# A change to a kernel

A Trainium2 kernel in raw Bass. Each change is traced through the code before it is run; then its result is given, and at the end why.

## The inputs

From the reference program:

~~~python
D_MODEL = 1024
BATCH = 1
SEQ = 512
DEPTH = 2
DEC_BATCH = 8
DEC_SEQ = 8
PAST_LEN = 4096
PAGE_SIZE = 128
N_META = 16
H_RET = 4
DK_RET = 128
DV_RET = 128
H_HGRN = 4
DK_HGRN = 128
DV_HGRN = 128
D_RET = H_RET * DV_RET
D_HGRN = H_HGRN * DV_HGRN
D_IN_AB = 2 * H_RET * DK_RET + 2 * D_RET + 2 * H_HGRN * DK_HGRN + 2 * D_HGRN
D_MIX_AB = D_RET + D_HGRN
RET_CHUNK = 128
HGRN_CHUNK = 16
ROPE_BASE = 10000.0
D_RNN = 1024
N_LRU_BLOCKS = 8
LRU_BLOCK = D_RNN // N_LRU_BLOCKS
CONV_W_LRU = 4
LRU_C = 8.0
D_FF = 2816
CONV_W_FFN = 3
LN_EPS = 1e-5
DEEPNORM_ALPHA = (2.0 * DEPTH) ** 0.25
DEEPNORM_BETA = (8.0 * DEPTH) ** -0.25
kernel_name = 'hybrid_retention_hgrn2_rglru_convffn_step'
~~~

The reference program's inputs, by name, type and shape:

~~~text
x_prompt: float32 [1, 512, 1024]
x_sample: float32 [8, 8, 1024]
state_ret: float32 [8, 4, 128, 128]
state_hgrn: float32 [8, 4, 128, 128]
state_rglru_h: float32 [8, 1024]
state_rglru_conv: float32 [8, 3, 1024]
state_ffn_conv: float32 [2, 8, 2, 2816]
meta_tokens: float32 [16, 1024]
w_in_ab: float32 [1024, 4096]
w_out_ab: float32 [1024, 1024]
hgrn_lb_logits: float32 [3, 512]
hgrn_norm_w: float32 [128]
w_in_c: float32 [1024, 2048]
conv_w_c: float32 [4, 1024]
conv_b_c: float32 [1024]
w_gate_a: float32 [8, 128, 128]
b_gate_a: float32 [1024]
w_gate_x: float32 [8, 128, 128]
b_gate_x: float32 [1024]
lru_lambda: float32 [1024]
w_out_c: float32 [1024, 1024]
ln_mix_g: float32 [2, 1024]
ln_mix_b: float32 [2, 1024]
ln_ffn_g: float32 [2, 1024]
ln_ffn_b: float32 [2, 1024]
w_ffn_up: float32 [2, 1024, 5632]
ffn_conv_w: float32 [2, 3, 2816]
ffn_conv_b: float32 [2, 2816]
w_ffn_down: float32 [2, 2816, 1024]
~~~

## The kernel

This version passes the check below. Parts that the changes do not touch are left out, as marked.

~~~python
from contextlib import ExitStack
import numpy as np
import concourse.bass as bass
from concourse import mybir
F32 = mybir.dt.float32
F32R = mybir.dt.float32r
BF16 = mybir.dt.bfloat16
I8 = mybir.dt.int8
ALU = mybir.AluOpType
ACT = mybir.ActivationFunctionType
P = 128
D = 1024
KT = D // P
META, SEQ, NB, NS = 16, 512, 8, 8
NP = META + SEQ
T = NP + NB * NS
HT = T // 2
BLK = NP // P
TAIL = T - BLK * P
TP = NP - BLK * P
# ... lines 21 to 31 left out
LU = CW - 1 + NP + NB * (NS + CW - 1)
FU = FW - 1 + NP + NB * (NS + FW - 1)
# ... lines 34 to 77 left out
H_STAGES = ([("begin", -15), ("diagonal", -12)] + [(f"level{i}", -14 + 3 * i) for i in range(1, 3)] + [("values", -7)]
            + [(f"level{i}", -14 + 3 * i) for i in range(3, 8)]
            + [("keys", 9), ("states", 12), ("output", 14), ("sample", 17), ("moment", 17), ("steps", 18), ("norm", 27)])
R_STAGES = [("rope_k", -22), ("rope_q", -15), ("keys", -9), ("scores", -8), ("kept", -7), ("values", -5), ("states", -3),
# ... lines 82 to 122 left out
INDEX = {place: n for n, place in enumerate(STREAM)}
PLACES = [(u, i) for u, i in STREAM if u not in IN_X]
PLACE_OF = {place: n for n, place in enumerate(PLACES)}
PAIRS = [u for u in range(U_ALL) if kind_of(u) in ("a", "p")]
PER_LAYER = len(PAIRS) // 2
PER_GROUP = PER_LAYER // (len(GROUPS) - 1)
RAWS = 4
def second(u):
    return kind_of(u) in ("b", "q")
def transfers(u, i):
    return 1 if single(u) or second(u) else 2
def made(u, i=0):
    return INDEX[u, i] - 1
LOADED = {}
for _n, (_u, _i) in enumerate(STREAM):
    _before = STREAM[_n - RAWS] if _n >= RAWS else None
    LOADED[_u, _i] = (LOADED[_before] if _before else 0) + (16 * transfers(_u, _i) if _n >= 2 else 0)
def slot(u, i=0):
    return PLACE_OF[u, i] % SLOTS
def unit_tiles(u):
    for base in (U_FFN0, U_FFN1):
        if base <= u < base + N_FFN and FFN[u - base][0] == "d":
            return GROUPS[FFN[u - base][2]]
    return KT
def layout(names):
    at, out = 0, {}
    for name, w in names:
        out[name] = (at, w)
        at += w
    return out, at
# ... lines 153 to 159 stand in the diff
    ("ln_mix_g", 2 * KT), ("ln_mix_b", 2 * KT), ("ln_ffn_g", 2 * KT), ("ln_ffn_b", 2 * KT),
    ("conv_w_c", CW * KT), ("conv_b_c", KT), ("b_gate_a", KT), ("b_gate_x", KT), ("lru_lambda", KT),
    ("ffn_conv_w", 2 * FW * FT), ("ffn_conv_b", 2 * FT), ("lb", 3 * HEADS), ("norm_w", 1),
    ("h0", KT * NB), ("lconv0", KT * NB * (CW - 1)), ("fconv0", 2 * FT * NB * (FW - 1)),
])
SMALL, NSMALL = layout([
    ("h_p", KT), ("h_s", KT * NB), ("lc_p", KT * (CW - 1)), ("lc_s", KT * NB * (CW - 1)),
    ("fc_p", 2 * FT * (FW - 1)), ("fc_s", 2 * FT * NB * (FW - 1)),
])
PLACE = [0, 2, 1, 3]
EVEN, ODD = 0, 2 * P
def token_order():
    i = np.arange(P)
    return np.concatenate([i, 2 * P + i, 2 * P - 1 - i, 4 * P - 1 - i, np.arange(BLK * P, T)])
def constants():
    c = np.zeros((P, NCONST), np.float32)
    def put(name, a):
        at, w = CONST[name]
        c[:a.shape[0], at:at + w] = a
    put("ident", np.eye(P))
    put("mean_d", np.full((P, P), 1.0 / D))
    put("mean_h", np.full((P, P), 1.0 / P))
    half = P // 2
    inv = np.float32(10000.0) ** (-np.arange(half, dtype=np.float32) / np.float32(half))
    pos = np.concatenate([np.arange(NP), np.tile(PAST + np.arange(NS), NB)]).astype(np.float32)[token_order()]
    ang = (pos[None, :] * inv[:, None]).astype(np.float32).astype(np.float64)
    put("cos", np.concatenate([np.cos(ang), np.cos(ang)]))
    put("sin", np.concatenate([-np.sin(ang), np.sin(ang)]))
    gamma = 1.0 - 2.0 ** (-5.0 - np.arange(HEADS))
    i = np.arange(P)
    tail = np.arange(TAIL)
    seq = np.where(tail < TP, 0, 1 + (tail - TP) // NS)
    off = np.where(tail < TP, tail, (tail - TP) % NS)
    length = np.where(tail < TP, TP, NS)
    scale = P ** -0.5
    dm, wq, wk, dec = [], [], [], []
    for g in gamma:
        full = np.where(i[None, :] >= i[:, None], g ** np.maximum(i[None, :] - i[:, None], 0.0), 0.0) * scale
        part = np.zeros((P, TAIL))
        ok = (seq[None, :] == seq[:, None]) & (off[None, :] >= off[:, None])
        part[:TAIL] = np.where(ok, g ** np.maximum(off[None, :] - off[:, None], 0.0), 0.0) * scale
        dm += [full, full[::-1, ::-1], part]
        wq.append(np.tile(np.concatenate([g ** (i + 1.0), g ** (P - i * 1.0), g ** (off + 1.0)]), (P, 1)))
        col = np.zeros((P, 3))
        col[:, 0] = g ** (P - 1.0 - i) * scale
        col[:, 1] = g ** (i * 1.0) * scale
        col[:TAIL, 2] = g ** (length - 1.0 - off) * scale
        wk.append(col)
        dec.append(np.tile([g ** float(P), g ** float(TP), g ** float(NS)], (P, 1)))
    put("dmask", np.concatenate(dm, 1))
    put("wq", np.concatenate(wq, 1))
# ... lines 211 to 216 stand in the diff
    i = np.arange(P)
    out = [(i[None, :] == i[:, None])]
    for sz in LEVELS:
        pair, right = i // (2 * sz), i // sz % 2 == 1
        for keys, queries in ((right, i[~right]), (~right, i[right])):
            out += 2 * [keys[:, None] & (pair[:, None] == pair[queries][None, :])]
    return np.concatenate(out, 1).astype(np.int8)
NMASK = P + len(LEVELS) * 2 * P
G_AT = [0]
for _n in [T // 2, T // 4, T // 8, NP // 16, BLK * P // 32, BLK * P // 64, BLK * P // P]:
    G_AT.append(G_AT[-1] + _n)
def trunk(nc, xT, xP, weights, gates, params, consts, tables, s_ret, s_hgrn, yT, ret_out, hgrn_out, small_out):
    with ExitStack() as ctx:
        def sb(name, shape, dt=F32):
            return ctx.enter_context(nc.sbuf_tensor(name, shape, dt))
        def sem(name):
            return ctx.enter_context(nc.semaphore(name))
        raw = sb("raw", [P, RAWS, KT * P])
        whi = sb("whi", [P, SLOTS, KT * P], F32R)
        wlo = sb("wlo", [P, SLOTS, KT * P], F32R)
        xhi = sb("xhi", [P, KT, T], F32R)
        xlo = sb("xlo", [P, KT, T], F32R)
        hhi = sb("hhi", [P, KT, T], F32R)
        hlo = sb("hlo", [P, KT, T], F32R)
        at_stage = schedule()
        Y = sb("Y", [P, KT, T])
        scratch_at = nc.sbuf_base
        S = sb("S", [P, 13, SCRW])
        CH = sb("CH", [P, NCONST - NKEPT])
# ... lines 246 to 252 stand in the diff
        kT, VX = KV[:, 0:BLK + 1, :], KV[:, BLK + 1:, :]
        Sc = S[:, 11:13, :].rearrange("p a b -> p (a b)")[:, 0:(BLK + 2) * P].rearrange("p (a b) -> p a b", a=BLK + 2)
        C = sb("C", [P, NKEPT])
        W = sb("W", [P, NPARAM])
        small = KV[:].rearrange("p a b -> p (a b)")[:, 0:NSMALL]
        lbc = sb("lbc", [P, 8 * HEADS])
        lbl = sb("lbl", [P, 3 * HEADS])[:]
        lam = sb("lam", [P, 7 * KT])
        GW = S0[:].rearrange("p a b c -> p (a b c)")
        PS = ctx.enter_context(nc.psum_tensor("PS", [P, 8, 512], F32))
# ... lines 263 to 269 stand in the diff
            at, w = CONST[name]
            if at >= NKEPT:
                return CH[0:rows, at - NKEPT + a:at - NKEPT + (w if b is None else b)]
            return C[0:rows, at + a:at + (w if b is None else b)]
        def par(name, i, n=1):
            at, _ = PARAM[name]
            return W[:, at + i:at + i + n]
        def out_small(name, i, n):
            at, _ = SMALL[name]
            return small[:, at + i:at + i + n]
        def halves(row):
            return row.rearrange("p (a b) -> p a b", a=2)
        def batches(row, b=NB):
            return row.rearrange("p (b s) -> p b s", b=b)
        w_raw = [sem(f"weights_loaded{i}") for i in range(RAWS)]
        w_first = [[sem(f"weights{i}_half{j}_loaded") for j in range(2)] for i in range(2)]
        w_first_hi, w_first_lo = sem("first_weights_hi"), sem("first_weights_lo")
        w_hi, w_lo = sem("weights_hi"), sem("weights_lo")
        full = [sem("acc0_full"), sem("acc1_full")]
        free = [sem("acc0_free"), sem("acc1_free")]
        loaded, lb_loaded, tables_loaded, consts_loaded = (
            sem("parameters_loaded"), sem("bounds_loaded"), sem("tables_loaded"), sem("constants_loaded"))
        gw_loaded = sem("gate_weights_loaded")
        x_loaded = [sem(f"x{i}_loaded") for i in range(KT)]
        x_hi, x_lo = sem("x_hi_ready"), sem("x_lo_ready")
        vt_sb, vt_ps, v_ok = sem("values_in_sbuf"), sem("values_turned_in_psum"), sem("values_ready")
        st_in = [sem("even_states_loaded"), sem("odd_states_loaded")]
        st_out, st_new = sem("states_stored"), sem("states_stepped")
        act_s, dve_s, pool_s = sem("act_step"), sem("dve_step"), sem("pool_step")
        lb_a, lb_d = sem("bound_act"), sem("bound_dve")
        cleared = sem("scores_cleared")
        kw_ok = sem("kq_ready")
        kt_ps, kt_ok = sem("keys_turned_in_psum"), sem("keys_turned")
# ... lines 303 to 308 stand in the diff
            sem("o_rstd_ready"), sem("o_mixed"), sem("mixed_hi"), sem("mixed_lo"))
        u_sb, conv, gel, hmul, h_hi, h_lo = (sem("u_in_sbuf"), sem("conv_done"), sem("gelu_done"), sem("h_ready"),
                                             sem("h_hi_ready"), sem("h_lo_ready"))
        sq_ok, sums, ln_ps, var, ln_r, ln_c, ln_x = (
            sem("y_squared"), sem("y_sums_ready"), sem("ln_moments_in_psum"), sem("ln_var_ready"),
            sem("ln_rstd_ready"), sem("ln_centred"), sem("ln_output"))
        mu_copied, r_copied, pool_row = sem("ln_mean_copied"), sem("ln_root_copied"), sem("ln_row_by_gpsimd")
        last_row = sem("last_row_by_vector")
        x_back = sem("last_rows_of_x_taken")
        opened, half_sums, last_sums = sem("opening_tile_first_half_full"), sem("second_half_summed"), sem("last_half_tile_summed")
        first_half, y_half, mu_sq = sem("last_tile_first_half_full"), sem("last_tile_half_added"), sem("ln_mean_squared")
        pads = sem("pads_ready")
        w_sums = [sem(f"weight_sums_of_group{i}") for i in range(2 * (len(GROUPS) - 1))]
        h_made = sem("h_of_pair_made")
        prod, p_kept, t_made, c_done = (
            sem("pair_products_done"), sem("pair_products_kept"), sem("pair_sum_made"), sem("pair_rows_made"))
        xt_sum, xt_hi, xt_lo = sem("input_sums_made"), sem("input_sums_hi"), sem("input_sums_lo")
        tapped = sem("first_tap_done")
        r_hi, r_lo = sem("recurrent_rows_hi"), sem("recurrent_rows_lo")
        xc_ok = sem("xc_ready")
        la, aa, w2, mult, hsc = sem("log_a_ready"), sem("a_ready"), sem("one_minus_a2_ready"), sem("sqrt_ready"), sem("h_scanned")
        gate_ps, gate_sb = sem("gates_in_psum"), sem("gates_in_sbuf")
        lam_a, half_b = sem("lambda_exp"), sem("half_biases_ready")
        y_out = sem("outputs_stored")
        block = ctx.enter_context(nc.Block())
        def steps(eng, chain):
            count = {}
            def done(ins, signal=None, value=None):
                s = chain if signal is None else signal
                count[id(s)] = count.get(id(s), 0) + 1
                ins.then_inc(s, 1)
                eng.wait_ge(s, value or count[id(s)])
# ... lines 341 to 355 left out
        def place_used(eng, place):
            if place < 0:
                return
            u, i = PLACES[place]
# ... lines 360 to 383 left out
        def span(half, at=0):
            w = (T - at) // 2
            return slice(at + half * w, at + half * w + w)
        R_F, R_HQ, R_HG = 0, 1, 2
        R_K, R_KS, R_Q, R_QS, R_RG = 3, 4, 5, 6, 7
        KL, QR, G, HAT, HO, HSQ, VT, RAT, RO, RSQ, KK = range(11)
# ... lines 390 to 412 left out
        def q_state(n, a, b):
            return s(KL if odd(a) else QR, a, b) if is_h(n) else Y[:, R_QS, a:b]
# ... lines 415 to 484 left out
        def _(pool):
            def load_states(n):
                src = (s_hgrn if is_h(n) else s_ret)[:, n // 2, :, :].rearrange("b d v -> d b v")
                pool.dma_start(S0[:, n % 2, :, :], src).then_inc(st_in[n % 2], 16)
            def store_states(n):
                pool.wait_ge(st_new, n + 1)
                dst = hgrn_out if is_h(n) else ret_out
                pool.dma_start(dst[1:1 + NB, n // 2, :, :].rearrange("b d v -> d b v"),
                               S0[:, n % 2, :, :]).then_inc(st_out, 16)
# ... lines 494 to 496 left out
            def sum_step(group, step):
# ... lines 498 to 501 left out
                to, source, add = SUM_STEPS[step]
# ... lines 503 to 505 left out
                if step:
                    pool.wait_ge(w_sums[group], 16 * step)
# ... lines 508 to 545 left out
            for ln in range(3):
# ... lines 547 to 564 left out
                if ln:
                    for step in range(len(SUM_STEPS)):
                        sum_step(1 + ln, step)
# ... lines 568 to 580 left out
        def _(pe):
# ... lines 582 to 585 left out
            def gemm(u, hi, lo, k_ready=None, k0=0, both=False, side=None, per=1):
                n = unit_tiles(u)
                for k in range(n):
# ... lines 589 to 591 left out
                    for i in range(2 if both else 1):
# ... lines 593 to 601 left out
                        for half in range(2):
                            t = span(half, off(u + i))
                            mm = products(a[:, half, 0:wid(u + i)], high(u + i)[:, cols], low(u + i)[:, cols],
                                          hi[:, k, t], lo[:, k, t], k == 0, k == n - 1)
                        if k == n - 1:
                            mm.then_inc(full[(u + i) % 2], 1)
                    if side:
                        side(u, k)
                        if both:
                            side(u + 1, k)
            def half_product(u, half, k, hi, lo, signal=None, third=None, norm=None):
# ... lines 613 to 621 left out
                    pe.wait_ge(y_half, 8 * third + 3 + u % 2)
                dst = acc_of(u)[:, half, 0:wid(u)] if third is None else PS[:, 5 + 2 * (u % 2), 0:wid(u)]
                t = span(half, off(u))
                mm = products(dst, high(u)[:, cols], low(u)[:, cols],
                              hi[:, k, t], lo[:, k, t], k == 0, k == n - 1)
                if k == n - 1 and half:
                    mm.then_inc(full[u % 2], 1)
                elif k == n - 1 and signal is not None:
                    mm.then_inc(signal, 1)
            def last_tiles(u, ln):
                n = unit_tiles(u)
                for half in range(2):
                    for i in range(4):
                        for k in range(n):
                            half_product(u + i, half, k, hhi, hlo, first_half, ln if i > 1 else None)
                            if half and i == 0 and k == n // 2:
                                moments_of_first_half(ln)
                            if half and i == 3 and k == n - 2 and ln == 3:
                                moments_of_second_half(ln, False)
                if ln == 3:
                    moments_of_second_half(ln, True)
            def first_tiles(u, ln):
                for half in range(2):
                    lags = LAGS if half == 0 else [0, 0]
                    for step in range(KT + max(lags)):
                        if step < KT:
                            pe.wait_ge(x_lo, KT * (1 + 2 * ln + half) + step + 1)
# ... lines 649 to 657 stand in the diff
                            half_product(u + 2, half, k, xhi, xlo, norm=ln)
            def blocks():
                return [(b * P, P if b < BLK else TAIL) for b in range(BLK + 1)]
            def turn_keys(n):
                if is_h(n):
                    pe.wait_ge(z_ok, 8 * (n // 2) + 8)
                    pe.wait_ge(at_ok, score_count(n + 1))
                else:
                    pe.wait_ge(kw_ok, n // 2 + 1)
                if n:
                    pe.wait_ge(rstd, n)
                for a, w in blocks():
                    mm = pe.transpose(SC[0:w, a:a + P], keys_row(n, a, a + w), const("ident"))
                mm.then_inc(kt_ps, 1)
            def turn_values(n):
                if n == 0:
                    pe.wait_ge(consts_loaded, 32)
                pe.wait_ge(vt_sb, n + 1)
                pe.wait_ge(at_ok, score_count(n) + 1)
                for a, w in blocks():
                    mm = pe.transpose(OT[0:w, a:a + P], s(VT, a, a + w), const("ident"))
                mm.then_inc(vt_ps, 1)
            def diagonal(n):
                pe.wait_ge(z_ok, 8 * (n // 2) + 1)
                if n:
                    pe.wait_ge(st_new, n)
                for a, w in blocks():
                    mm = pe.matmul(OT[0:w, a:a + w], keys_row(n, a, a + w), Y[:, R_HQ, a:a + w], start=True, stop=True)
                mm.then_inc(sc_ps, 1)
            def level(n, i):
                sz = LEVELS[i - 1]
                pe.wait_ge(kk_ok, len(LEVELS) * (n // 2) + i)
                if i == 1 and n:
                    pe.wait_ge(rstd, n)
                bank, within = PS[:, 4 + i % 2, :], [[2 * sz, P // (2 * sz)], [1, sz]]
                for c in range(BLK // 2):
                    queries = in_two(s(KL, ODD + c * P), s(QR, EVEN + c * P + sz), within)
                    out = bank[:, 0:2 * P].rearrange("p (e c w) -> p e c w", e=2, c=BLK // 2)[:, :, c, :]
                    mm = pe.matmul(out, s(KK, c * P, c * P + P), queries, start=True, stop=True)
                a, w = BLK * P, level_width(sz) - BLK * P
                if w:
                    mm = pe.matmul(bank[0:w, 2 * P:2 * P + w // 2], s(KL, a, a + w), right_half(QR, sz, a, a + w),
                                   start=True, stop=True)
                mm.then_inc(sc_ps, 1)
            def retention_scores(n):
                pe.wait_ge(st_new, n)
                for a, w in blocks():
                    mm = pe.matmul(OT[0:w, a:a + w], Y[:, R_K, a:a + w], Y[:, R_Q, a:a + w], start=True, stop=True)
                mm.then_inc(sc_ps, 1)
            def steps_of_states(n):
                v = V[:, n % 2, :, :]
                pe.wait_ge(v_ok, n + 1)
                pe.wait_ge(at_ok, score_count(n + 1))
                pe.wait_ge(kt_ok, n + 1)
                for b in range(BLK + 1):
# ... lines 713 to 718 stand in the diff
                for b in range(BLK):
                    a = PLACE[b] * P
                    mm = pe.matmul(OT[:, a:a + P], v[:, PLACE[b], :], s(at, a, a + P), start=True, stop=(b == 0))
                    if b == 1:
                        pe.wait_ge(sc_ok, n + 1)
                    if b:
# ... lines 725 to 734 stand in the diff
                if is_h(n):
                    pe.wait_ge(o_sq, n + 1)
                pe.wait_ge(vx_ok, n + 1)
                for c in range(2):
                    mm = pe.matmul(OT[:, 512 * c:512 * c + 512], kT[0:TAIL, BLK, :],
                                   VX[0:TAIL, 4 * c:4 * c + 4, :].rearrange("p b v -> p (b v)"), start=True, stop=True)
                mm.then_inc(dx_ps, 1)
            def mean_of(row):
                for half in range(2):
                    mm = pe.matmul(PS[:, 4 + half, 0:HT], const("mean_h"), s(row, half * HT, half * HT + HT),
                                   start=True, stop=True)
                mm.then_inc(st_ps, 1)
            def head_side(u, k):
                for name, n in at_stage.get((u, k), []):
                    if name == "diagonal":
                        diagonal(n)
                    elif name.startswith("level"):
                        level(n, int(name[5:]))
                    elif name == "keys":
                        turn_keys(n)
                    elif name == "scores":
                        retention_scores(n)
                    elif name == "values":
                        turn_values(n)
                    elif name == "states":
                        steps_of_states(n)
# ... lines 761 to 770 left out
            def moments_of_first_half(ln):
                pe.wait_ge(sums, ln + 1)
                for i in range(2):
                    mm = pe.matmul(PS[:, 4 + 2 * i, 0:wid_ln(ln)], const("mean_d"), s(Z0 + i)[:, span(0, off_ln(ln))],
                                   start=True, stop=True)
                mm.then_inc(ln_ps, 1)
            def moments_of_second_half(ln, last):
                w, cols = wid_ln(ln), span(1, off_ln(ln))
                squares = SQ_BANK[ln][1]
                if ln < 3:
                    pe.wait_ge(last_sums, 2 * ln + 1 + last)
                    mm = pe.matmul(PS[:, squares if last else 5, 0:w], const("mean_d"), s(Z0 + last)[:, cols],
                                   start=True, stop=True)
                    if last:
                        mm.then_inc(ln_ps, 1)
                    return
                if not last:
                    pe.wait_ge(half_sums, 6 * ln + 5)
                    pe.matmul(PS[:, 5, 0:w], const("mean_d"), s(Z0)[:, cols], start=True, stop=False)
                    return
                pe.wait_ge(half_sums, 6 * ln + 6)
                pe.matmul(PS[:, squares, 0:w], const("mean_d"), s(Z1)[:, cols], start=True, stop=False)
                pe.wait_ge(y_half, 8 * ln + 8)
                pe.matmul(PS[:, 5, 0:w], const("mean_d"), Y[:, KT - 1, cols], start=False, stop=True)
                pe.wait_ge(sq_ok, (KT + 4) * ln + KT + 4)
                pe.matmul(PS[:, squares, 0:w], const("mean_d"), s(T1)[:, cols], start=False, stop=True).then_inc(ln_ps, 1)
            def pair_of_tiles(ua):
# ... lines 798 to 809 left out
                for i, (moving, bank) in enumerate(order):
# ... lines 811 to 819 left out
                    place, which = pair_place(ua, i)
                    if i % 2 == 0:
                        weights_ready(pe, *place)
                    for k in range(half):
                        cols = slice(k * P, k * P + P)
                        h, lo = moving(k)
                        mm = products(PS[:, bank, 0:w], high(*place)[:, which][:, cols], low(*place)[:, which][:, cols], h, lo,
                                      k == 0 and i < 4, k == half - 1, i >= 4)
                        if i == PRODUCTS - 1 and k < 2:
                            mm.then_inc(full[(ua + k) % 2], 1)
                    mm.then_inc(prod, 1)
# ... lines 831 to 848 left out
            for _ in range(4):
                pe.matmul(PS[:, 7, 0:HT], s(HAT, 0, P), s(HAT, 0, HT), start=True, stop=True)
            gemm(0, xhi, xlo, x_lo, 0, both=True, side=head_side)
            for u in range(2, U_OUTAB):
                gemm(u, xhi, xlo, side=head_side)
            gemm(U_OUTAB, hhi, hlo, mix_lo, 0, both=True, side=head_side)
# ... lines 855 to 858 left out
            def gates(m):
# ... lines 860 to 862 left out
                for g in range(2):
                    if m:
                        pe.wait_ge(gate_sb, 2 * m - 1 + g)
                    for half in range(2):
                        mm = pe.matmul(PS[:, 4 + 2 * g + half, 0:HT], GW[:, g * D + m * P:g * D + m * P + P],
                                       Y[:, m, half * HT:half * HT + HT], start=True, stop=True)
                    mm.then_inc(gate_ps, 1)
# ... lines 870 to 881 left out
        def _(act):
# ... lines 883 to 885 left out
            def weights_hi(u, i=0):
# ... lines 887 to 895 left out
                act.activation(high(u, i)[:, 0:n], raw_of(u, i), ACT.Copy).then_inc(w_hi, 1)
            def first_hi(i, j):
# ... lines 898 to 900 left out
                act.activation(whi[:, i, cols], raw[:, i, cols], ACT.Copy).then_inc(w_first_hi, 1)
            def evac_head(n, part):
# ... lines 903 to 908 left out
                if part == 2:
                    if n:
                        act.wait_ge(vt_ps, n)
                    done(act.activation(halves(s(VT)), a[:, :, 0:HT], ACT.Copy), vt_sb)
                    act.sem_inc(f, 1)
                elif is_h(n):
                    if part == 0:
                        done(act.activation(halves(Y[:, R_F, :]), a[:, :, 0:HT], ACT.Tanh, scale=0.5), f, u // 2 + 1)
                    elif part == 1:
                        done(act.activation(halves(Y[:, R_HQ, :]), a[:, :, 0:HT], ACT.Copy), f, u // 2 + 1)
# ... lines 919 to 922 left out
                else:
                    row, swapped = [(R_K, R_KS), (R_Q, R_QS)][part]
                    h = P // 2
                    done(act.activation(halves(Y[0:h, swapped, :]), a[h:P, :, 0:HT], ACT.Copy))
                    done(act.activation(halves(Y[h:P, swapped, :]), a[0:h, :, 0:HT], ACT.Copy))
                    done(act.activation(halves(Y[:, row, :]), a[:, :, 0:HT], ACT.Copy), f, u // 2 + 1)
            def values(n):
                act.wait_ge(vt_ps, n + 1)
                done(act.activation(V[:, n % 2, 0:BLK, :], OT[:, 0:BLK * P].rearrange("p (b d) -> p b d", b=BLK), ACT.Copy))
                done(act.activation(V[0:TAIL, n % 2, BLK, :], OT[0:TAIL, BLK * P:BLK * P + P], ACT.Copy), v_ok)
            def keys(n):
                act.wait_ge(kt_ps, n + 1)
                src = SC[:, 0:BLK * P].rearrange("p (b d) -> p b d", b=BLK)
                tail = SC[0:TAIL, BLK * P:BLK * P + P]
                if is_h(n):
                    done(act.activation(kT[:, 0:BLK, :], src, ACT.Copy))
                    done(act.activation(kT[0:TAIL, BLK, :], tail, ACT.Copy), kt_ok)
                else:
                    h = n // 2
                    for e in range(2):
                        done(act.activation(kT[:, 2 * e:2 * e + 2, :], src[:, 2 * e:2 * e + 2, :], ACT.Identity,
                                            scale=const("wk", 3 * h + e, 3 * h + e + 1)))
                    done(act.activation(kT[0:TAIL, BLK, :], tail, ACT.Identity,
                                        scale=const("wk", 3 * h + 2, 3 * h + 3, TAIL)), kt_ok)
            def pack_keys(n, i):
# ... lines 948 to 950 left out
                done(act.activation(in_two(s(KK), s(KK, sz), within), in_two(s(KL, EVEN), s(QR, ODD + sz), within),
                                    ACT.Copy), kk_ok)
            def output(n):
                act.wait_ge(o_ps, n + 1)
                done(act.activation(s(o_row(n)), OT[:, 0:T], ACT.Copy), o_sb)
                if is_h(n):
                    done(act.activation(s(HSQ), OT[:, 0:T], ACT.Square), o_sq)
            def centred(n):
                act.wait_ge(cen, n // 2 + 1)
                done(act.activation(s(RSQ), s(RO), ACT.Square), o_sq)
            def root(n):
                act.preload_act_table_set("natural_log_exp_and_others")
                act.wait_ge(st_ps, moment_count(n + 1))
                row = s(sq_row(n))
                done(act.activation(halves(row), PS[:, 4:6, 0:HT], ACT.Ln, bias=const("eps")))
                done(act.activation(row, row, ACT.Exp, scale=-0.5), rstd)
                act.preload_act_table_set("silu_and_others")
            def mixed(n):
                act.wait_ge(mixn, n + 1)
                done(act.activation(hhi[:, n, :], s(sq_row(n)), ACT.Copy), mix_hi)
            def head_side(u, k):
                for name, n in at_stage.get((u, k), []):
                    if name == "keys":
                        keys(n)
                    elif name == "begin":
                        pack_keys(n, 1)
                    elif name.startswith("level") and int(name[5:]) < len(LEVELS):
# ... lines 978 to 983 stand in the diff
                        centred(n)
                    elif name == "moment":
                        root(n)
                    elif name == "norm":
                        mixed(n)
            def squares(u, m):
                act.wait_ge(free[u % 2], u // 2 + 1)
                done(act.activation(s(T0 + m % 2, off(u)), Y[:, m, off(u):], ACT.Square), sq_ok)
            def layer_norm(ln, u):
                which, layer = ("ffn" if ln % 2 else "mix"), ln // 2
                w, at = wid_ln(ln), off_ln(ln)
                def square(m, half):
                    act.wait_ge(y_half, 8 * ln + 4 * half + (m - KT + 4) + 1)
                    if half and m >= KT - 2:
                        act.wait_ge(half_sums, 6 * ln + 2 * (m - KT + 3))
                    done(act.activation(s(T0 + m % 2)[:, span(half, at)], Y[:, m, span(half, at)], ACT.Square), sq_ok)
                def mean(half):
                    act.wait_ge(ln_ps, 2 * ln + half + 1)
                    done(act.activation(s(T1)[:, span(half, at)], PS[:, 4 + half, 0:w], ACT.Square), mu_sq)
                    if ln == 3 and half:
                        act.activation(s(MU)[:, span(half, at)], PS[:, 4 + half, 0:w], ACT.Copy).then_inc(mu_copied, 1)
                def root(half):
                    act.wait_ge(var, 2 * ln + half + 1)
                    v = s(T1)[:, span(half, at)]
                    done(act.activation(v, v, ACT.Ln, bias=const("eps")))
                    done(act.activation(PS[:, SQ_BANK[ln][half], 0:w], v, ACT.Exp, scale=-0.5), ln_r)
                    if ln == 3 and half:
                        act.activation(s(RSTD)[:, span(half, at)], v, ACT.Exp, scale=-0.5).then_inc(r_copied, 1)
                def shifted(half, i):
# ... lines 1013 to 1021 left out
                    if ln < 3:
                        if half == 0 and first + n > KT - 4:
                            slot_used(act, u + 2 if first + n > KT - 2 else u + 1)
                        act.activation(xhi[:, first:first + n, span(half, at)], Y[:, first:first + n, span(half, at)],
                                       ACT.Copy).then_inc(x_hi, 1)
# ... lines 1027 to 1061 left out
            def ffn(layer):
# ... lines 1063 to 1065 left out
                def history(j):
                    jj = layer * FT + j
                    act.wait_ge(conv, jj - 1)
                    tail = S[:, j % 2, FW - 1 + NP:FU].rearrange("p (b s) -> p b s", b=NB)
                    hist = par("fconv0", jj * NB * (FW - 1), NB * (FW - 1))
                    done(act.activation(tail[:, :, 0:FW - 1], batches(hist), ACT.Copy))
                def first_tap(j):
# ... lines 1073 to 1075 left out
                    tail = r[:, FW - 1 + NP:FU].rearrange("p (b s) -> p b s", b=NB)
                    done(act.activation(out_small("fc_p", jj * (FW - 1), FW - 1), r[:, NP:NP + FW - 1], ACT.Copy))
                    done(act.activation(batches(out_small("fc_s", jj * NB * (FW - 1), NB * (FW - 1))),
                                        tail[:, :, NS:], ACT.Copy))
# ... lines 1080 to 1087 left out
                def keep_product(n, i):
# ... lines 1089 to 1091 left out
                    done(act.activation(columns_of(PAIR_ROWS[kind][row], w)[:, c, :], PS[:, BANKS[kind][bank], 0:w],
                                        ACT.Copy), p_kept)
                def high_of_h(j, first):
                    act.wait_ge(h_made, layer * (FT - SINGLE) + j - SINGLE + 1)
                    done(act.activation(hhi[:, j - first, at:], s(4 + j % 2, at), ACT.Copy), h_hi)
# ... lines 1097 to 1130 left out
                def input_sums_hi(k):
# ... lines 1132 to 1134 left out
                    for r in range(2):
                        act.wait_ge(xt_sum, KT * layer + 2 * k + r + 1)
                        act.activation(XT[:, 2 * r:2 * r + 2, 0, k, 0:w], columns_of((KEPT, MORE)[r], w),
                                       ACT.Copy).then_inc(xt_hi, 1)
                for i, (kind, j, g, first) in enumerate(FFN):
# ... lines 1140 to 1151 left out
                    if kind == "u":
# ... lines 1153 to 1156 left out
                        tail = r[:, FW - 1 + NP:FU].rearrange("p (b s) -> p b s", b=NB)
                        smp = a[:, 1, NP - mid:wid(u)].rearrange("p (b s) -> p b s", b=NB)
                        hist = par("fconv0", jj * NB * (FW - 1), NB * (FW - 1))
                        done(act.activation(tail[:, :, 0:FW - 1], batches(hist), ACT.Copy))
# ... lines 1161 to 1164 left out
                        done(act.activation(r[:, FW - 1 + at:FW - 1 + mid], a[:, 0, 0:wid(u)], ACT.Copy))
                        wait_full(u)
                        done(act.activation(tail[:, :, FW - 1:], smp, ACT.Copy))
                        done(act.activation(r[:, FW - 1 + mid:FW - 1 + NP], a[:, 1, 0:NP - mid], ACT.Copy), u_sb,
                             layer * (FT + KT) + j + 1)
                        act.sem_inc(free[u % 2], 1)
                        done(act.activation(out_small("fc_p", jj * (FW - 1), FW - 1), r[:, NP:NP + FW - 1], ACT.Copy))
                        done(act.activation(batches(out_small("fc_s", jj * NB * (FW - 1), NB * (FW - 1))),
                                            tail[:, :, NS:], ACT.Copy))
                    elif kind == "v":
# ... lines 1175 to 1178 left out
                        done(act.activation(hhi[:, j - first, at:], s(4 + j % 2, at), ACT.Copy), h_hi)
# ... lines 1180 to 1186 left out
            def split_x(k):
                act.wait_ge(x_loaded[k], 16)
                done(act.activation(xhi[:, k, :], Y[:, k, :], ACT.Copy), x_hi)
# ... lines 1190 to 1231 left out
            def branch(u, m):
# ... lines 1233 to 1237 left out
                tail = r[:, n + NP:LU].rearrange("p (b s) -> p b s", b=NB)
                smp = a[:, 1, NP - HT:HT].rearrange("p (b s) -> p b s", b=NB)
                done(act.activation(tail[:, :, 0:n], batches(par("lconv0", m * NB * n, NB * n)), ACT.Copy))
# ... lines 1241 to 1244 left out
                done(act.activation(r[:, n:n + HT], a[:, 0, 0:HT], ACT.Copy))
                wait_full(u)
                done(act.activation(tail[:, :, n:], smp, ACT.Copy))
                done(act.activation(r[:, n + HT:n + NP], a[:, 1, 0:NP - HT], ACT.Copy), u_sb, FT + m + 1)
                act.sem_inc(free[u % 2], 1)
                done(act.activation(out_small("lc_p", m * n, n), r[:, NP:NP + n], ACT.Copy))
                done(act.activation(batches(out_small("lc_s", m * NB * n, NB * n)), tail[:, :, NS:], ACT.Copy))
            def gates_of(m):
                if m >= 2:
                    act.wait_ge(hsc, m // 2)
                for g in range(2):
                    act.wait_ge(gate_ps, 2 * m + g + 1)
                    done(act.activation(halves(pair((RP, IP)[g], m % 2)), PS[:, 4 + 2 * g:6 + 2 * g, 0:HT], ACT.Tanh,
# ... lines 1258 to 1271 left out
            def mix_high(p):
                act.wait_ge(hmul, p + 1)
                done(act.activation(hhi[:, 2 * p:2 * p + 2, DEAD:], by_row(GEL)[:, :, DEAD:], ACT.Copy), r_hi)
# ... lines 1275 to 1304 left out
        def _(dve):
# ... lines 1306 to 1334 left out
            def kept(n, i):
                if i == 0:
# ... lines 1337 to 1339 left out
                    src, m, w = OT, M[:, 0:P], P
# ... lines 1341 to 1346 left out
                src = PS[:, 4 + i % 2, :]
# ... lines 1348 to 1372 left out
            def rope(n, row, swapped, out):
                free_of(PARTS * n + (0 if row == R_K else 1))
                r, w = Y[:, row, :], Y[:, swapped, :]
                done(tt(r, r, const("cos"), ALU.mult))
                done(tt(w, w, const("sin"), ALU.mult))
                done(tt(r, r, w, ALU.add), out)
            def rope_q(n):
                h = n // 2
                rope(n, R_Q, R_QS, None)
                w = const("wq", h * (2 * P + TAIL), (h + 1) * (2 * P + TAIL))
# ... lines 1383 to 1385 left out
            def decay(n, b):
# ... lines 1387 to 1390 left out
                return const("rdec", 3 * h + b // BLK, 3 * h + b // BLK + 1)
            def sample_decay(n, b):
# ... lines 1393 to 1395 left out
                return const("rdec", 3 * h + 2, 3 * h + 3)
            def values_by_sample(n):
# ... lines 1398 to 1401 left out
                done(tt(VX[0:TAIL, :, :],
                        V[0:TAIL, n % 2, BLK, :].rearrange("p (n v) -> p n v", n=1).broadcast_to([TAIL, NB, P]),
                        const("batch", rows=TAIL).rearrange("p (n v) -> p n v", v=1).broadcast_to([TAIL, NB, P]),
                        ALU.mult), vx_ok)
            def states(n):
# ... lines 1407 to 1409 left out
                done(dve.tensor_copy(Sc[:, 1, :], SC[:, 0:P]))
                for b in range(1, BLK):
                    a = PLACE[b] * P
                    done(stt(Sc[:, b + 1, :], Sc[:, b, :], decay(n, b), SC[:, a:a + P], ALU.mult, ALU.add))
                done(stt(Sc[:, BLK + 1, :], Sc[:, BLK, :], decay(n, BLK), SC[:, BLK * P:BLK * P + P],
                         ALU.mult, ALU.add), sc_ok)
            def centred(n):
                dve.wait_ge(st_ps, moment_count(n) + 1)
                done(tt(halves(s(RO)), halves(s(RO)), PS[:, 4:6, 0:HT], ALU.subtract), cen)
# ... lines 1419 to 1440 left out
            def sample_states(n):
                dve.wait_ge(dx_ps, n + 1)
                for b in range(NB):
                    done(stt(S0[:, n % 2, b, :], S0[:, n % 2, b, :], sample_decay(n, b),
                             OT[:, b * P:b * P + P], ALU.mult, ALU.add), st_new if b == NB - 1 else None)
            def keep_retention(n):
                h = n // 2
                dve.wait_ge(sc_ps, score_count(n + 1))
                c = const("dmask", h * (2 * P + TAIL), (h + 1) * (2 * P + TAIL))
                a = BLK * P
                done(tt(by_place(s(RAT, 0, a)), by_place(OT[:, 0:a]), by_place_of(c[:, 0:2 * P]), ALU.mult))
                done(tt(S[0:TAIL, RAT, a:T], OT[0:TAIL, a:T], c[0:TAIL, 2 * P:], ALU.mult), at_ok)
            def head_side(u, k):
                for name, n in at_stage.get((u, k), []):
# ... lines 1455 to 1469 left out
                    elif name == "states":
                        states(n)
# ... lines 1472 to 1513 left out
            def layer_norm(u, ln, from_x):
                which, layer = ("ffn" if ln % 2 else "mix"), ln // 2
                w, at = wid_ln(ln), off_ln(ln)
                def add_half(i, half):
# ... lines 1518 to 1523 left out
                    a = PS[:, 1 + 2 * i, 0:w] if i > 1 else acc[(u + i) % 2][:, half, 0:w]
# ... lines 1525 to 1545 left out
                def variance(half):
                    dve.wait_ge(mu_sq, 2 * ln + half + 1)
                    v = s(T1)[:, span(half, at)]
                    done(tt(v, PS[:, SQ_BANK[ln][half], 0:w], v, ALU.subtract), var)
                def rows_of(half):
                    return LAST_ROWS if ln == 3 and half else NORM_ROWS[half]
                def over_rows(bank, n):
                    return PS[:, bank:bank + 1, 0:w].broadcast_to([P, n, w])
# ... lines 1554 to 1560 left out
                def scaled(half, i):
# ... lines 1562 to 1568 left out
                    for m in range(first, first + n):
                        y = Y[:, m, span(half, at)]
                        done(stt(y, y, par(f"ln_{which}_g", layer * KT + m), PS[:, SQ_BANK[ln][half], 0:w], ALU.mult, ALU.mult),
# ... lines 1572 to 1616 left out
            def ffn(layer):
# ... lines 1618 to 1638 left out
                def pair_rows(n, j, i):
# ... lines 1640 to 1644 left out
                    b, c, e = (PS[:, BANKS[kind][q], 0:w] for q in (1, 2, 3))
                    of_u = kind == "a"
                    cuts = [slice(0, NP - mid), slice(NP - mid, w)] if of_u else [slice(0, w)]
                    def rows(j, half):
# ... lines 1649 to 1653 left out
                        return [r[:, FW - 1 + mid:FW - 1 + NP],
                                r[:, FW - 1 + NP:FU].rearrange("p (b s) -> p b s", b=NB)[:, :, FW - 1:]]
# ... lines 1656 to 1674 left out
                def gated_row(j):
                    dve.wait_ge(gel, layer * FT + j + 1)
                    y, ht = S[:, 2 + j % 2, :], S[:, 4 + j % 2, :]
                    done(tt(ht[:, at:NP], ht[:, at:NP], y[:, at:NP], ALU.mult))
                    yt = y[:, NP + FW - 1:FU].rearrange("p (b s) -> p b s", b=NB)[:, :, 0:NS]
                    done(tt(batches(ht[:, NP:T]), batches(ht[:, NP:T]), yt, ALU.mult), h_made)
# ... lines 1681 to 1726 left out
                for i, (kind, j, g, first) in enumerate(FFN):
# ... lines 1728 to 1743 left out
                    elif kind == "v":
# ... lines 1745 to 1753 left out
                        done(tt(ht[:, mid:NP], a[:, 1, 0:NP - mid], y[:, mid:NP], ALU.mult))
                        yt = y[:, NP + FW - 1:FU].rearrange("p (b s) -> p b s", b=NB)[:, :, 0:NS]
                        done(tt(batches(ht[:, NP:T]), a[:, 1, NP - mid:wid(u)].rearrange("p (b s) -> p b s", b=NB), yt,
# ... lines 1757 to 1829 left out
            def convolve(m):
# ... lines 1831 to 1838 left out
                done(stt(Y[:, m, 0:NP], r[:, q:q + NP], w, t[:, 0:NP], ALU.mult, ALU.add))
                def tail(row):
                    return row[:, q + NP:LU].rearrange("p (b s) -> p b s", b=NB)
                done(stt(batches(Y[:, m, NP:T]), tail(r)[:, :, q:], w, tail(t)[:, :, 0:NS], ALU.mult, ALU.add), xc_ok)
# ... lines 1843 to 1850 left out
            first = slice(NP, T, NS)
# ... lines 1852 to 1856 left out
            def recurrence(p):
# ... lines 1858 to 1865 left out
                done(dve.tensor_copy(out_small("h_p", 2 * p, 2), by_row(SCAN)[:, :, NP - 1]))
                done(dve.tensor_copy(out_small("h_s", 2 * p * NB, 2 * NB).rearrange("p (a b) -> p a b", a=2),
                                     by_row(SCAN)[:, :, NP + NS - 1:T:NS]))
# ... lines 1869 to 1902 left out
def level_width(sz):
    return T if 2 * sz <= NS else (NP if 2 * sz <= TP else BLK * P)
# ... lines 1905 to 1944 left out
def kernel(**inputs):
# ... lines 1946 to 1948 left out
    x = np.concatenate([i["meta_tokens"], i["x_prompt"][0], i["x_sample"].reshape(NB * NS, D)], 0)
    params = np.zeros((P, NPARAM), np.float32)
    def put(name, a):
        at, w = PARAM[name]
        params[:, at:at + w] = a
    for name in ("ln_mix_g", "ln_mix_b", "ln_ffn_g", "ln_ffn_b", "conv_w_c", "conv_b_c", "b_gate_a", "b_gate_x",
                 "lru_lambda", "ffn_conv_w", "ffn_conv_b"):
        put(name, columns(i[name]))
    put("lb", columns(i["hgrn_lb_logits"]))
    put("norm_w", i["hgrn_norm_w"][:, None])
    put("h0", i["state_rglru_h"].reshape(NB, KT, P).transpose(2, 1, 0).reshape(P, -1))
    put("lconv0", i["state_rglru_conv"].reshape(NB, CW - 1, KT, P).transpose(3, 2, 0, 1).reshape(P, -1))
    put("fconv0", i["state_ffn_conv"].reshape(2, NB, FW - 1, FT, P).transpose(4, 0, 3, 1, 2).reshape(P, -1))
# ... lines 1962 to 1978 left out
    out = (
        y[META:NP][None], y[NP:].reshape(NB, NS, D),
# ... lines 1981 to 1988 left out
    return tuple(np.ascontiguousarray(a) for a in out)
~~~

## The check

Each version is built for the chip and then run in the instruction-level simulator with its race detector on. The run must end, and the outputs must be finite and agree with the reference within bounds. A version can fail by a data race, a semaphore race, a deadlock, NaN or inf, wrong values, a read of memory that it has not written, or a refusal by the build. The simulator fills memory that was never written with NaN and refuses most reads of bytes that still belong to an earlier tile. The race detector takes semaphore waits and drains, with what follows from them, as order. Queue order serves between TensorE's matmuls and transposes, except in the row-tile case below; on another engine it does not order a compute instruction's write after an earlier compute instruction's read, whatever the distance. It also counts as data races, when nothing orders them, two engines on one PSUM bank and 32-partition quadrant, reads included; two matmuls from different row tiles of one tiling mode into one bank and quadrant; and two Pool instructions in which different Q7 cores both read or both write the same 16 partitions, the cores being counted from each operand's start partition. A wait on an engine's compute instruction covers its earlier compute instructions. Most reads of SBUF or PSUM bytes last written under another tensor's name are refused, padding included.

## Change 1, to the kernel above

~~~diff
--- before.py
+++ after.py
@@ -153,7 +153,7 @@
 CONST, NCONST = layout([
     ("mean_d", P), ("eps", 1), ("zero", 4), ("ident", P), ("mean_h", P), ("cos", T), ("sin", T),
     ("dmask", HEADS * (2 * P + TAIL)), ("wq", HEADS * (2 * P + TAIL)), ("wk", HEADS * 3), ("rdec", HEADS * 3),
-    ("batch", NB),
+    ("batch", NB), ("place", 32),
 ])
 NKEPT = CONST["ident"][0]
 PARAM, NPARAM = layout([
@@ -211,6 +211,7 @@
     put("wk", np.concatenate(wk, 1))
     put("rdec", np.concatenate(dec, 1))
     put("batch", (seq[:, None] == 1 + np.arange(NB)[None, :]).astype(np.float32))
+    put("place", (i[:, None] % 32 == np.arange(32)[None, :]) & (i[:, None] % 32 // NS == i[:, None] // 32))
     put("eps", np.full((P, 1), EPS))
     return c
 def level_masks():
@@ -246,7 +247,7 @@
         V = sb("V", [P, 2, BLK + 1, P])
         S0 = sb("S0", [P, 2, NB, P])
         M = sb("M", [P, NMASK], I8)
-        rest = sb("rest", [P, 256])
+        S0_OUT = sb("sample_state_products", [P, 2, P])
         W_SUMS = nc.dram_tensor("weight_sums", (len(PAIRS), P, 4 * HALF), F32, kind="Internal").ap()
         XT = nc.alloc_sbuf_tensor_at("XT", [P, 4, 2, KT // 2, HT], F32R, offset=scratch_at + 11 * SCRW * 4)
         KV = sb("KV", [P, BLK + 1 + NB, P])
@@ -263,7 +264,7 @@
         acc = [PS[:, 0:2, :], PS[:, 2:4, :]]
         SC = PS[:, 4:6, :].rearrange("p a b -> p (a b)")
         OT = PS[:, 6:8, :].rearrange("p a b -> p (a b)")
-        side = [SC, OT]
+        SO = PS[:, 7, P:3 * P].rearrange("p (a b) -> p a b", a=2)
         def acc_of(u):
             return PS[:, 4:8:2, :] if u in THIRD else PS[:, 5:8:2, :] if u in FOURTH else acc[u % 2]
         def const(name, a=0, b=None, rows=P):
@@ -303,6 +304,7 @@
         vx_ok = sem("values_by_sample_ready")
         kk_ok = sem("level_keys_packed")
         z_ok, sc_ps, at_ok = sem("level_operands"), sem("scores_in_psum"), sem("scores_kept")
+        so_ps, so_sb = sem("sample_state_products_in_psum"), sem("sample_state_products_kept")
         ds_ps, dx_ps, sc_ok = sem("state_steps_in_psum"), sem("sample_steps_in_psum"), sem("states_ready")
         o_ps, o_sb, o_sq, st_ps, cen, rstd, mixn, mix_hi, mix_lo = (
             sem("o_in_psum"), sem("o_kept"), sem("o_squared"), sem("o_moments_in_psum"), sem("o_centred"),
@@ -649,9 +651,9 @@
                         for i, lag in enumerate(lags):
                             if 0 <= step - lag < KT:
                                 half_product(u + i, half, step - lag, xhi, xlo, None if i else opened)
-                        if half == 0 and step == 2:
+                        if half == 0 and step == 3:
                             moments_of_second_half(ln, False)
-                        elif half == 0 and step == 3:
+                        elif half == 0 and step == 4:
                             moments_of_second_half(ln, True)
                     if u + 2 in THIRD:
                         for k in range(KT):
@@ -713,6 +715,15 @@
                     w = P if b < BLK else TP
                     mm = pe.matmul(SC[:, b * P:b * P + P], kT[0:w, b, :], v[0:w, b, :], start=True, stop=True)
                 mm.then_inc(ds_ps, 1)
+                products_with_sample_states(n)
+            def products_with_sample_states(n):
+                pe.wait_ge(st_in[n % 2], 16 * (n // 2 + 1))
+                for r in range(2):
+                    for g in range(4):
+                        c = NP + 32 * r
+                        mm = pe.matmul(SO[32 * g:32 * g + 32, r, :], q_state(n, c, c + 32), S0[:, n % 2, 4 * r + g, :],
+                                       start=True, stop=True, tile_position=(0, 32 * g))
+                mm.then_inc(so_ps, 1)
             def outputs(n):
                 v = V[:, n % 2, :, :]
                 at = at_row(n)
@@ -725,10 +736,10 @@
                         mm = pe.matmul(OT[:, a:a + P], Sc[:, b, :], q_state(n, a, a + P), start=False, stop=True)
                 a = BLK * P
                 pe.matmul(OT[:, a:NP], Sc[:, BLK, :], q_state(n, a, NP), start=True, stop=False)
-                pe.wait_ge(st_in[n % 2], 16 * (n // 2 + 1))
-                for b in range(NB):
-                    c = NP + NS * b
-                    pe.matmul(OT[:, c:c + NS], S0[:, n % 2, b, :], q_state(n, c, c + NS), start=False, stop=False)
+                pe.wait_ge(so_sb, n + 1)
+                for r in range(2):
+                    c = NP + 32 * r
+                    pe.matmul(OT[:, c:c + 32], S0_OUT[:, r, :], const("place"), start=False, stop=False)
                 pe.matmul(OT[:, a:T], v[0:TAIL, BLK, :], S[0:TAIL, at, a:T], start=False, stop=True).then_inc(o_ps, 1)
             def sample_steps(n):
                 pe.wait_ge(o_sb, n + 1)
@@ -978,6 +989,9 @@
                         pack_keys(n, int(name[5:]) + 1)
                     elif name == "values":
                         values(n)
+                    elif name == "states":
+                        act.wait_ge(so_ps, n + 1)
+                        done(act.activation(S0_OUT[:], SO, ACT.Copy), so_sb)
                     elif name == "output":
                         output(n)
                     elif name == "mean":
~~~

### Trace

1. The hunks, in order.
 - `CONST` gains `("place", 32)` after `batch`, so `NCONST` and `CH` grow by 32 columns (128 bytes per partition).
 - `put("place", ...)` fills it with a [128, 32] mask.
 - `rest` [P, 256] leaves; `S0_OUT` [P, 2, P] arrives.
 - `side = [SC, OT]` leaves; `SO = PS[:, 7, P:3 * P]` arrives: bank 7, columns 128 to 383.
 - Semaphores `so_ps` and `so_sb` arrive.
 - `first_tiles` moves the two `moments_of_second_half` calls from steps 2 and 3 to 3 and 4.
 - `steps_of_states` now also calls `products_with_sample_states`: eight column-tiled matmuls into `SO`.
 - `outputs` swaps the `st_in` wait and eight matmuls for a `so_sb` wait and two matmuls.
 - ACT's `head_side` gains a `states` branch copying `SO` to `S0_OUT`.

2. The sizes. NP = 16 + 512 = 528, T = 528 + 64 = 592, BLK = 4, TAIL = 80. `rest` held 256 × 4 = 1024 bytes, and `S0_OUT` holds 2 × 128 × 4 = 1024 bytes. Net growth is the 128 bytes of `CH`. The total cannot be formed from the printed lines. Uses of `rest` or the list `side` in omitted lines are not visible.

3. Is the arithmetic right? For r, g the stationary operand is `q_state(n, c, c + 32)` with c = 528 or 560, and the moving operand is state 4r + g, [128, 128]. The output is [32, 128] at partitions 32g. Within partition group g only rows 8g to 8g + 7 belong to sequence 4r + g. `place` is one where i % 32 == j and i % 32 // 8 == i // 32, so column j selects partition 32·(j // 8) + j. For j = 0 that is partition 0; for j = 13, partition 45 (group 1, row 13); for j = 31, partition 127. The second product writes `OT[:, c:c + 32]` as `S0_OUT.T @ place`, which is [value, query]. Each sample query receives its own state, so the values agree with the removed loop.

4. Are the operands legal? K = 128, M = 32, N = 128, output in one bank, output start partitions 0, 32, 64, 96 with `tile_position=(0, 32 * g)`. The Trainium skill's TensorE page ties the column tile to the output's start partition, and these match. All eight use row tile 0, so the rule about different row tiles does not apply. `S0_OUT` is SBUF, written by ACT, all 128 partitions, before PE waits on `so_sb`.

5. Do the accumulation bits survive? Each product uses `start=True`, clearing bits in bank 7 of its own quadrant, and none accumulates. In `outputs` the first bank 7 matmul is `OT[:, a:NP]` with start=True over 128 partitions, clearing the bank's bits and setting columns 0 to 15. The two `place` matmuls find clear bits at columns 16 to 79 and overwrite; the last matmul adds over all 80. That is the intended sum.

6. Are the earlier reads of bank 7 finished before the products write it? `OT` is banks 6 and 7. `values(n)` on ACT ends with `v_ok`, waited on as `v_ok, n + 1`. Score reads by DVE end with `at_ok`, waited on as `score_count(n + 1)`. DVE's `sample_states(n - 1)` ends with `st_new`, on which `diagonal(n)` and `retention_scores(n)` waited. ACT's `output(n - 1)` was covered by the `o_sb` wait in `sample_steps`, and for `is_h` heads by its `o_sq` wait as well. The write side of the products is therefore ordered.

7. Are the products' inputs ready? `S0` is guarded by `st_in[n % 2], 16 * (n // 2 + 1)`, now waited on earlier: 16 for n = 0 and n = 1, 32 for n = 2, 64 for n = 7. For retention, `rope_q` precedes `keep_retention` in the visible score dependency, and the wait on `at_ok` follows that. For the other heads the final writers of the query row are in omitted lines.

8. Is ACT's read of `SO` ordered before PE's next write to bank 7? ACT does `act.wait_ge(so_ps, n + 1)` and then reads columns 128 to 383 of bank 7 on all partitions, signalling `so_sb`. PE proceeds. In `outputs`, blocks b = 0 to 3 write `OT[:, a:a + P]` with a = 0, 256, 128, 384, all in bank 6. Next, with a = 512, comes `pe.matmul(OT[:, a:NP], Sc[:, BLK, :], q_state(n, a, NP), start=True, stop=False)`. Columns 512 to 527 of `OT` are columns 0 to 15 of bank 7. Only the following line is `pe.wait_ge(so_sb, n + 1)`. So the first write to bank 7 precedes the wait.

9. Does another wait close that gap? The one wait before it in `outputs` is `sc_ok`, from DVE's `states`. DVE copies `SC` in banks 4 and 5 and forms `Sc`, following `ds_ps`. `ds_ps` is incremented by a matmul ahead of the products in PE's order, so it covers neither them nor the copy that waits for them. Three lines of waits in DVE's `states` are omitted, but the change leaves them untouched and `so_sb` is new, so they cannot name it. `v_ok` and `kt_ok` come from ACT instructions ahead of the copy in this head. For `is_h` heads, `states` stands at 12 and `output` at 14, two stages apart; the gemm steps between them could carry an ACT increment only incidentally, through a weight or accumulator wait, and no printed line makes one follow the copy.

10. Does the disjointness of columns help? Columns 0 to 15 and 128 to 383 share no bytes. The PSUM page of the Trainium skill says any two engines on one bank and quadrant at once collide, even at disjoint columns. The check counts this as a data race. Both accesses cover all four quadrants, so all four conflict.

11. The remaining places. `S0_OUT` reuse: ACT's copy for n + 1 waits on `so_ps` = n + 2, from a PE instruction after `outputs(n)`, so the earlier read is covered. A later `sample_steps` write over `SO` waits on `o_sb`, an ACT signal after the copy. The stepped-back moments in `first_tiles` now wait for one more `x_lo` row each; the producers' interleaving is partly omitted, so whether a cycle forms cannot be settled here.

12. Weighing. The mathematics and tile positions hold. The unordered pair in step 8 exists for each head: PE's start of the tail accumulation in bank 7 against ACT's copy of `SO` from bank 7, with the wait one line too late. The moved moments are the lesser risk. The forecast is a PSUM bank conflict reported as a data race.

Verdict before the run: it fails with a data race (chance of passing: 9 in 100).

### Result

The version failed with a data race.

~~~text
PsumBankConflict: PSUM bank conflict (core 0): PE WRITE(PS) and the earlier Activation READ(PS) both use PSUM bank 7, partitions 0-31, and nothing orders them: the earlier instruction is Activation instruction #42 and engine PE is only synchronized with Activation instructions through #41.
Prior Instruction I-11851 : ACT Activation wait:S[sample_state_products_in_psum]>=1 out=[dt.float32@sample_state_products_set:[[256, 128], [1, 256]]] in=[dt.float32@PS_set+3712:[[4096, 128], [1, 256]], 0, 1, 0] func=ActivationFunctionType.Copy  update:S[sample_state_products_kept]++1
Current Instruction I-1495 :  PE Matmult out=[dt.float32@PS_set+3584:[[4096, 128], [1, 16]]] in=[dt.float32@S_set+1136:[[8112, 128], [1, 16]], dt.float32@S_set+7376:[[8112, 128], [1, 128]]] start_tensor_calc=True stop_tensor_calc=False tile_size=(128, 128) tile_position=(0, 0) 
~~~

## Trying a fix

Step 8 found it: the PE Matmult I-1495, 16 columns at offset +3584 in bank 7, is `OT[:, a:NP]`; Activation instruction #42, I-11851, copies `SO` from +3712. PE is synchronized only through #41 because `pe.wait_ge(so_sb, n + 1)` follows that matmul.

~~~diff
--- before.py
+++ after.py
@@ -736,6 +736,6 @@
                         mm = pe.matmul(OT[:, a:a + P], Sc[:, b, :], q_state(n, a, a + P), start=False, stop=True)
                 a = BLK * P
+                pe.wait_ge(so_sb, n + 1)
                 pe.matmul(OT[:, a:NP], Sc[:, BLK, :], q_state(n, a, NP), start=True, stop=False)
-                pe.wait_ge(so_sb, n + 1)
                 for r in range(2):
                     c = NP + 32 * r
~~~

The copy of `SO` then ends before the first write of `outputs` to bank 7; the four earlier blocks stay in bank 6. No byte, count or matmul is added, and the copy needs only `so_ps`, which precedes `outputs` on PE, so no cycle forms through it. What remains is a fault hidden behind this one, most likely around the moved moments in `first_tiles` or a query row whose writer is left out. Chance of passing: 85 in 100.

The patched version passed the check.

The run confirms that the patched version passes the check, and with it that the reported conflict is gone and no second fault showed; it was not run on a chip. The patch cures the fault: the copy's own signal now orders it before the tail's first matmul. It gives up only the freedom of that one matmul to run beside the copy. The change is otherwise kept whole.

## Why change 1 failed

That two engines on one bank and quadrant need an order, even at disjoint bytes, comes from the check's rules and the Trainium skill's PSUM page. Before the change ACT had no copy of `SO` between `steps_of_states` and `outputs`, so `pe.matmul(OT[:, a:NP], ...)` had no such reader to wait for.

If the two overlap on a chip, the skill says a collision at disjoint columns raises `PSUM_COLLISION` and colliding readers mostly get wrong data, so harm is possible. Whether they overlap in time was not run.

The trace in hindsight. The forecast was right, and step 8 decided it.

Step 9's search for an incidental closing wait rested partly on left-out lines; the message settles it for the reported pair. Step 11 left the moved moments open; the patched version keeps them and passed the check. Step 7's left-out writers of the query row are settled the same way, in the simulator only.

To carry over. When a PSUM region is carved from a bank that other matmuls also write, its reader on another engine must be ordered before the next matmul into that bank and quadrant, by a wait on it or by what follows from another wait. A wait placed only before the first use of the copied data can come too late.
